# A change to a kernel

A Trainium2 kernel in raw Bass. Each change is traced through the code before it is run; then its result is given, and at the end why.

## The inputs

From the reference program:

~~~python
D_MODEL = 2048
BATCH = 1
SEQ = 256
DEPTH = 2
GRID_W = 64
CTX_LEN = 256
N_MIXERS = 2
N_RET_LAYERS = (DEPTH + 1) // 2
N_ATTN_LAYERS = DEPTH // 2
RET_HEADS = 8
RET_DK = D_MODEL // RET_HEADS
RET_DV = 2 * RET_DK
RET_CHUNK = 128
RET_QK_W = RET_HEADS * RET_DK
RET_V_W = RET_HEADS * RET_DV
RET_IN = 2 * RET_QK_W + 2 * RET_V_W
ATTN_HEADS = 16
ATTN_KV_HEADS = 4
ATTN_HEAD_DIM = D_MODEL // ATTN_HEADS
ATTN_GROUP = ATTN_HEADS // ATTN_KV_HEADS
WINDOW = 128
ATTN_BLOCK = 128
ATTN_Q_W = ATTN_HEADS * ATTN_HEAD_DIM
ATTN_KV_W = ATTN_KV_HEADS * ATTN_HEAD_DIM
ATTN_IN = 2 * ATTN_Q_W + 2 * ATTN_KV_W
ROPE_BASE = 10000.0
EPS = 1e-6
NEG_INF = -1e30
DEPTH_2 = 1
MEM_LEN = 256
HEAD_DIM = 128
MOBA_HEADS = 8
MOBA_BLOCK = 256
MOBA_TOPK = 3
MOBA_Q_CHUNK = 16
DIL_CONFIGS = ((128, 1), (512, 4), (2048, 16))
DIL_HEADS_PER_GROUP = 4
MEM_HEADS = 4
MEM_HEAD_DIM = 256
ROPE_THETA = 10000.0
RMS_EPS = 1e-6
NEG = -1e30
N_BRANCH = 3
W_A = MOBA_HEADS * HEAD_DIM
def setup_inputs(seed=0):
    out = dict(first_inputs(seed))
    for name, value in second_inputs(seed + 1).items():
        if name != "x":
            out[name + "_2"] = value
    return out
def setup_inputs(seed=0):
    import zlib
    import numpy as np
    out = dict(_drawn_inputs(seed))
    spreads = {}
    factors = {'ada_b': 5.337,
     'ret_norm_gain': 2.804,
     'attn_q_gain': 8.0,
     'attn_k_gain': 8.0,
     'attn_sink': 8.0,
     'norm_in_g_2': 6.421,
     'norm_mem_g_2': 8.0}
    for name, (base, spread) in spreads.items():
        noise = np.random.default_rng([zlib.crc32(name.encode()), seed]).standard_normal(out[name].shape)
        drawn = base * np.exp(spread * noise) if base else spread * noise
        out[name] = __import__('jax').numpy.asarray(drawn.astype(out[name].dtype))
    for name, factor in factors.items():
        out[name] = (out[name] * factor).astype(out[name].dtype)
    return out
~~~

## The kernel

This version passes the check below. Parts that the changes do not touch are left out, as marked.

~~~python
from contextlib import ExitStack
import numpy as np
import concourse.bass as bass
from concourse import mybir
F32, F32R, BF16 = mybir.dt.float32, mybir.dt.float32r, mybir.dt.bfloat16
ALU, ACT = mybir.AluOpType, mybir.ActivationFunctionType
AX = mybir.AxisListType
P = 128
D_MODEL = 2048
KT = D_MODEL // P
L = 256
T = 2 * L
DEPTH = 2
RET_HEADS, RET_DK, RET_DV = 8, 256, 512
RET_Q, RET_V = RET_HEADS * RET_DK, RET_HEADS * RET_DV
ATTN_HEADS, ATTN_KV, HEAD = 16, 4, 128
# ... lines 17 to 39 left out
LAT, SIDE, BOTH = slice(0, L), slice(L, T), slice(0, T)
def columns(sizes):
    at, out = 0, {}
# ... lines 43 to 59 left out
        at, n = TABLES[name]
# ... lines 61 to 108 left out
    def tile(what, name, n0, k_tiles=KT):
# ... lines 110 to 225 left out
    def up(self, *what, by=1):
        self.n += by
        self.values[what] = self.n
        return self.sem, by
    def at(self, *what):
        return self.sem, self.known.get(what, 1)
    def now(self):
        return self.sem, self.n
class Banks:
# ... lines 235 to 245 left out
    def hold(self, *what):
        self.held.add(self.values[what][0])
# ... lines 248 to 253 left out
    def up(self, *what):
        return self.sems[self.of(*what)], 1
    def at(self, *what):
        b, n = self.known.get(what, (0, 1))
        return self.sems[b], n
SIGNALS = (
    "cond_act", "cond_done", "dve_step", "act_step", "tables_set", "ada_turned",
    "bias1", "squared", "sq_sum", "meaned", "rstd", "h_raw", "h_mod", "h_hi", "h_lo", "mv_turned",
# ... lines 262 to 279 left out
class Memory:
    def __init__(self, nc, ctx):
# ... lines 282 to 291 left out
        at = nc.sbuf_base
# ... lines 293 to 298 left out
        self.ones_mean = sb("ones_mean", [P, P])
        self.par = sb("par", [P, PARAMS_N])
        self.tab = sb("tab", [P, TABLES_N])
        self.sq = [sb(f"sq{i}", [P, T]) for i in range(2)]
        self.sq_sum = sb("sq_sum", [P, T])
# ... lines 304 to 317 left out
        at, sb = stage()
# ... lines 319 to 342 left out
        at, sb = stage()
# ... lines 344 to 362 left out
        at, sb = stage()
# ... lines 364 to 371 left out
        self.b_k, self.b_q = self.res[:, 3:6, SIDE], self.res[:, 0:3, SIDE]
        self.b_g = self.res[:, 15:16, SIDE]
        self.b_v = self.res[:, 6:9, SIDE].rearrange("p a (t b) -> p a t b", t=2)
        self.b_pt = self.res[:, 9:15, SIDE]
# ... lines 376 to 385 left out
    def kv(self, k):
        return self.h2_hi[:, k, SIDE].bitcast(F32)
    def param(self, name, k=0, n=None):
        at, size = PARAMS[name]
        return self.par[:, at + k:at + k + n] if n else self.par[:, at:at + size]
    def table(self, name):
        at, size = TABLES[name]
# ... lines 393 to 396 left out
    at = TABLES["diff"][0] + DIFF0 - P * mt + shift
# ... lines 398 to 402 left out
        slot, before = SLOT[c], BEFORE[c]
# ... lines 404 to 412 left out
def tensor_program(nc, m, s):
# ... lines 414 to 429 left out
    def tile(what, cols, k_tiles=KT, k0=0, acts=None):
        xh, xl = acts or ((m.h_hi, m.h_lo) if what[0] in ("qk", "g") else (m.h2_hi, m.h2_lo))
        out = bank(*what)[:, 0:cols.stop - cols.start]
        for first in range(0, k_tiles, 8):
            if what == ("mk", 0):
                pe.wait_ge(*s["h_lo"].at("mem", first + 7))
# ... lines 436 to 438 left out
            for k in range(first, first + 8):
                w = slice((k - first) * P, (k - first + 1) * P)
                mm = product(out, (wh[:, w], wl[:, w]), (xh[:, k0 + k, cols], xl[:, k0 + k, cols]),
                             k == 0, k == k_tiles - 1)
            mm.then_inc(s.mm, 1)
    def pair(what, c, cols, acts, k0=0):
# ... lines 445 to 447 left out
        for j in range(2):
            for k in range(4):
                w = slice(k * 2 * P + j * P, k * 2 * P + (j + 1) * P)
                mm = product(outs[j][:, 0:cols.stop - cols.start], (wh[:, w], wl[:, w]),
                             (xh[:, k0 + k, cols], xl[:, k0 + k, cols]), k == 0, k == 3)
        mm.then_inc(s.mm, 1)
    def values_banks(what, tiles):
        return [bank(*what, t) for t in range(tiles)]
    def values_chunk(what, outs, c):
        wh, wl = weights(WHERE[what][c])
        xh, xl = (m.h_hi, m.h_lo) if what[0] == "v" else (m.h2_hi, m.h2_lo)
        first = SIDE.start if what[0] in ("mv", "bv") else 0
        for t, out in enumerate(outs):
            for k in range(2):
                kk = 2 * c + k
                a, w = slice(first + t * P, first + (t + 1) * P), slice(k * 512, (k + 1) * 512)
                mm = product(out[:, :], (xh[:, kk, a], xl[:, kk, a]), (wh[:, w], wl[:, w]), kk == 0, kk == KT - 1)
        mm.then_inc(s.mm, 1)
    def ada_chunk(layer, n, c):
        if c == 0:
            bank("ada", layer, n)
            banks.hold("ada", layer, n)
        out, chunk = m.psum[banks.values["ada", layer, n][0]], WHERE["ada", layer, n][c]
        pe.wait_ge(s.raw[SLOT[chunk]], 16 * USE[chunk])
        for j in range(4):
            mm = pe.matmul(out[32 * j:32 * j + 32, 0:L], m.cond[:, 4 * c + j, :],
                           m.raw[SLOT[chunk]][:, j * L:(j + 1) * L], start=c == 0, stop=c == 3)
        mm.then_inc(s.mm, 1)
        if c == 3:
            banks.drop("ada", layer, n)
    def ada(layer, n):
        for c in range(4):
            ada_chunk(layer, n, c)
    def ada_turn(layer, n):
        out = bank("ada_t", layer, n)
        pe.wait_ge(*banks.at("ada", layer, n))
        part = m.part[GROUPS.index((layer, n)) % 2]
        for j in range(2):
            mm = pe.matmul(out[:, 2 * j:2 * j + 2], part[:, j * P:(j + 1) * P], ones_parts, start=True, stop=True)
        mm.then_inc(*s["ada_turned"].up(layer, n))
    def beside(h, *place):
        chunks, _, turned = BESIDE[h].get(place, ((), (), ()))
        for layer, n in turned:
            ada_turn(layer, n)
        for layer, n, c in chunks:
            ada_chunk(layer, n, c)
    def mean(what, cols):
        out = bank("mean", what)
        pe.wait_ge(*s["sq_sum"].at(what, KT - 1))
        pe.matmul(out[:, 0:cols.stop - cols.start], m.ones_mean[:, :], m.sq_sum[:, cols], start=True, stop=True
                  ).then_inc(*s["meaned"].up(what))
    pe.wait_ge(*s["cond_done"].at())
    ada(0, 0)
    ada(0, 8)
    ada_turn(0, 0)
    mean("mem", SIDE)
    ada_turn(0, 8)
    for n in range(8):
        tile(("mk", n), SIDE)
        beside("start", "mk", n)
    for n in range(2):
        outs = values_banks(("mv", n), 2)
        for t in range(2):
            banks.hold("mv", n, t)
        for c in range(8):
            values_chunk(("mv", n), outs, c)
            beside("start", "mv", n, c)
            if c == 3 and n == 0:
                mean("x0", BOTH)
        for t in range(2):
            banks.drop("mv", n, t)
    outs = values_banks(("v", 0), 4)
    for t in range(4):
        banks.hold("v", 0, t)
    for c in range(8):
        pe.wait_ge(*s["h_lo"].at(0, 2 * c + 1))
        values_chunk(("v", 0), outs, c)
        beside("start", "v", c)
    for t in range(4):
        banks.drop("v", 0, t)
    for h in range(RET_HEADS):
        last = h == RET_HEADS - 1
        for j in range(4):
            tile(("qk", h, j), BOTH)
            beside(h, "t", j)
        for j in range(2):
            tile(("g", h, j), BOTH)
            beside(h, "t", 4 + j)
        outs = [bank("s", h, i) for i in range(3)]
        pe.wait_ge(*s["roped"].at(h, 3))
        for mt in range(2):
            for dt in range(2):
                mm = pe.matmul(outs[mt][:, :], m.qk[:, 2 + dt, L + mt * P:L + (mt + 1) * P], m.qk[:, dt, :],
                               start=dt == 0, stop=dt == 1)
        mm.then_inc(*s["scored"].up(h, "ctx"))
        for mt in range(2):
            for dt in range(2):
                mm = pe.matmul(outs[2][:, mt * L:(mt + 1) * L], m.qk[:, 2 + dt, mt * P:(mt + 1) * P], m.qk[:, dt, LAT],
                               start=dt == 0, stop=dt == 1)
        mm.then_inc(*s["scored"].up(h, "lat"))
        def outputs_of_head():
            pe.wait_ge(*banks.at("s", h, 2))
# ... lines 550 to 562 left out
        tile(("g", h, 2), BOTH)
        beside(h, "t", 6)
        if not last:
            tile(("g", h, 3), BOTH)
# ... lines 567 to 579 left out
        else:
            outputs_of_head()
            tile(("g", h, 3), BOTH)
# ... lines 583 to 589 left out
        for n in range(KT // 2):
            pair(("ret_out", h, n), FIRST["ret_out", h] + n, BOTH, (m.o_hi, m.o_lo))
    ada_turn(1, 21)
    ada(1, 22)
    mean("x1", BOTH)
# ... lines 595 to 601 left out
    def norm(what, i):
        out = bank("norm", *what)
        pe.wait_ge(*s["squared"].at(*what))
# ... lines 605 to 640 left out
    tile(("ak", 0), BOTH)
    for n in range(1, ATTN_KV):
        tile(("ak", n), BOTH)
# ... lines 644 to 648 left out
    for kv in range(ATTN_KV):
        last = kv == ATTN_KV - 1
# ... lines 651 to 658 left out
        def next_q(h):
            if not last:
# ... lines 661 to 687 left out
        for n in range(KT // 2):
            if n == 2 and not last:
                q_means(kv + 1)
            pair(("attn_out", kv, n), FIRST["attn_out", kv] + n, LAT, (m.a_o_hi, m.a_o_lo))
    for n in range(2):
# ... lines 693 to 695 left out
        for c in range(8):
            if n == 0:
                pe.wait_ge(*s["h_lo"].at("x2", 2 * c + 1))
            values_chunk(("bv", n), outs, c)
            if (n, c) == (0, 1):
                mean("x2", LAT)
                out = bank("x2_means")
                for t in range(2):
                    mm = pe.matmul(out[:, t:t + 1], m.sq_sum[:, t * P:(t + 1) * P], m.ones_mean[:, 0:1], start=True, stop=True)
# ... lines 705 to 791 left out
    for n in range(KT):
        tile(("wo", n), SIDE)
    mean("x3", LAT)
def scalar_program(nc, m, s, d):
# ... lines 796 to 806 left out
    def ahead(what, n=2):
        weights_to(WHERE[what][n - 1])
    def done(what, n=2):
# ... lines 810 to 812 left out
    def square(what, k, x):
        if k == 0:
            act.activation(x[0], x[1], ACT.Square).then_inc(*s["squared"].up(what, 0))
            return
        if k > 2:
            act.wait_ge(*s["sq_sum"].at(what, k - 2))
        act.activation(x[0], x[1], ACT.Square).then_inc(*s["squared"].up(what, k))
    def sq_out(k, cols):
        return m.sq_sum[:, cols] if k == 0 else m.sq[k % 2][:, cols]
# ... lines 822 to 824 left out
        at = GROUPS.index((layer, n))
# ... lines 826 to 834 left out
    def h_mods(layer, k, h_t):
# ... lines 836 to 839 left out
        for side, c in ((0, LAT), (1, SIDE)):
# ... lines 841 to 848 left out
    def values(what, tiles, v, cols=slice(0, 512)):
        for t in range(tiles):
            act.activation(v[:, t, cols], psum(*what, t)[:, :], ACT.Copy).then_inc(*banks.up(*what, t))
    def tanh(what, out, cols=LAT):
        ahead(what)
        done(what)
        act.activation(out, psum(*what)[:, cols], ACT.Tanh, scale=0.5).then_inc(*s["tanh"].up(*what))
# ... lines 856 to 868 left out
    for k in range(KT):
        if k % 4 == 0:
            act.wait_ge(s.load[f"mem_in{k // 4}"], 16)
        square("mem", k, (sq_out(k, SIDE), m.mem_raw[:, k, :]))
    def tokens_in(i):
        act.dma_start(m.res[:, 4 * i:4 * i + 4, :], d["tokens_in"][:, 4 * i:4 * i + 4, :]).then_inc(s.load[f"tok{i}"], 16)
    def x0_squares(i):
        if i % 2 == 0:
            act.wait_ge(s.load[f"tok{i // 2}"], 16)
        for k in (2 * i, 2 * i + 1):
            square("x0", k, (sq_out(k, BOTH), m.res[:, k, :]))
    ada_part(0, 0)
    root(("mean", "mem"), s["meaned"].at("mem"), m.rstd[:, SIDE])
    tokens_in(0)
    ada_part(0, 8)
    for k in range(KT):
        act.wait_ge(*s["h_raw"].at("mem", k))
        act.activation(m.h2_hi[:, k, SIDE], m.mem_t[k % 4], ACT.Copy).then_inc(*s["h_hi"].up("mem", k))
# ... lines 887 to 896 left out
    for n in range(2):
        for c in range(8):
# ... lines 899 to 906 left out
            if n == 0 and c == 3:
                root(("mean", "x0"), s["meaned"].at("x0"), m.rstd[:, :])
# ... lines 909 to 935 left out
    for h in range(RET_HEADS):
        last = h == RET_HEADS - 1
# ... lines 938 to 942 left out
        for mt in range(2):
            act.wait_ge(*s["decay_arg"].at(h, mt))
            act.activation(m.decay[:, mt, SIDE], m.decay[:, mt, SIDE], ACT.Exp)
# ... lines 946 to 948 left out
        for j in range(3):
            tanh(("g", h, j), m.g[:, j, :], BOTH)
# ... lines 951 to 959 left out
        if not last:
            tanh(("g", h, 3), m.g[:, 3, :], BOTH)
# ... lines 962 to 972 left out
        else:
            squares_of_head()
            tanh(("g", h, 3), m.g[:, 3, :], BOTH)
# ... lines 976 to 980 left out
        for n in range(KT // 2):
            weights_to(FIRST["ret_out", h] + n)
            if last:
                for j in range(2):
                    k = 2 * n + j
                    act.wait_ge(*banks.at("ret_out", h, n, j))
                    square("x1", k, (sq_out(k, BOTH), m.res[:, k, :]))
    ada_part(1, 22)
    root(("mean", "x1"), s["meaned"].at("x1"), m.rstd[:, :])
# ... lines 990 to 1002 left out
    def norm_squares(what, i, x, source):
        act.wait_ge(*source)
        act.activation(m.nsq[i][:, :], x, ACT.Square).then_inc(*s["squared"].up(*what))
# ... lines 1006 to 1013 left out
        at = h % 2 * L
# ... lines 1015 to 1058 left out
    for kv in range(ATTN_KV):
        last = kv == ATTN_KV - 1
# ... lines 1061 to 1072 left out
        def next_q(h):
            if not last:
                ahead(("aq", kv + 1, h))
                q_square(kv + 1, h)
        def next_swap(n):
            if not last:
# ... lines 1079 to 1103 left out
        for n in range(KT // 2):
            weights_to(FIRST["attn_out", kv] + n)
            if n == 2 and not last:
                q_root(kv + 1)
            if last:
                for j in range(2):
                    k = 2 * n + j
                    act.wait_ge(*banks.at("attn_out", kv, n, j))
                    square("x2", k, (sq_out(k, LAT), m.res[:, k, LAT]))
                for j in range(2):
                    k = 2 * n + j
                    act.activation(m.h2_hi[:, k, SIDE], m.res[:, k, LAT], ACT.Identity,
                                   scale=m.param("in_gain", k, 1)).then_inc(*s["h_hi"].up("x2", k))
# ... lines 1117 to 1119 left out
    for n in range(2):
        for c in range(8):
            weights_to(FIRST["bv", n] + c)
            if (n, c) == (0, 2):
# ... lines 1124 to 1126 left out
                root(("mean", "x2"), s["meaned"].at("x2"), m.rstd[:, LAT])
# ... lines 1128 to 1136 left out
    act.dma_start(m.h2_hi[:, 0:8, SIDE].bitcast(F32), d["mem_kv"][:, 0:8, :]).then_inc(s.load["kv_in"], 16)
    act.dma_start(m.h2_hi[:, 8:16, SIDE].bitcast(F32), d["mem_kv"][:, 8:16, :]).then_inc(s.load["kv_in"], 16)
# ... lines 1139 to 1214 left out
        act.wait_ge(s.load["kv_in"], 32)
        if h:
            act.wait_ge(*s["pv"].at("me", h - 1, 1))
        for t in range(2):
            i = act.activation(m.m_v[:, t, :], m.kv(h + (8 + 4 * t)), ACT.Copy)
        i.then_inc(*s["v_set"].up("me", h))
        softmax(("me", h), m.b_s, L, m.b_numbers, None)
    def gate(p, name, j, before):
        if before:
            act.wait_ge(*s["merged"].at(*before))
        ahead((name, p, j))
        done((name, p, j))
        act.activation(m.sig[j], psum(name, p, j)[:, LAT], ACT.Tanh, scale=0.5).then_inc(*banks.up(name, p, j))
    for p in range(KT // 2):
        weights_to(FIRST["pb", p])
        for j in range(2):
            if p == 0:
                ahead(("gb", p, j))
                memory_turns(MEM_HEADS - 1) if j == 0 else memory_outputs(MEM_HEADS - 1)
            gate(p, "gb", j, (p - 1, "gm", j) if p else None)
        for j in range(2):
            weights_to(FIRST["pa", p, j])
            gate(p, "ga", j, (p, "gb", j))
            weights_to(FIRST["pm", p, j])
            gate(p, "gm", j, (p, "ga", j))
            act.wait_ge(*s["merged"].at(p, "gm", j))
            act.activation(m.h2_hi[:, 2 * p + j, SIDE], m.merged[j], ACT.Copy).then_inc(*s["m_hi"].up(2 * p + j))
    for n in range(KT):
        ahead(("wo", n))
        act.wait_ge(*banks.at("wo", n))
        square("x3", n, (sq_out(n, LAT), m.res[:, n, LAT]))
    root(("mean", "x3"), s["meaned"].at("x3"), m.rstd[:, LAT])
def vector_program(nc, m, s):
    dve = nc.vector
    banks = s.banks
    step = s["dve_step"]
    split = [0]
    def weights_to(c, count=SLOTS):
        while split[0] < min(Q[c] + count, len(SPLIT)) and NEEDS[SPLIT[split[0]]] <= c:
            n, raw = split[0], SPLIT[split[0]]
            split[0] += 1
            dve.wait_ge(s.hi, n + 1)
            slot = n % SLOTS
            dve.tensor_tensor(m.w_lo[slot][:, :], m.raw[SLOT[raw]][:, :], m.w_hi[slot][:, :].bitcast(F32), ALU.subtract
                              ).then_inc(s.lo, 1)
    def ahead(what, n=2):
        weights_to(WHERE[what][n - 1])
    def done(what, n=2):
# ... lines 1263 to 1276 stand in the diff
            k, x = 2 * n + j, psum("ada_t", layer, n)[:, 2 * j:2 * j + 2]
            if KT <= k < 2 * KT:
                i = dve.tensor_scalar(m.mod[layer][:, k, :], x, m.bias1[:, layer, k - KT:k - KT + 1],
                                      m.param(f"gain{layer}", k - KT, 1), ALU.add, op1=ALU.mult)
            else:
                i = dve.tensor_scalar(m.mod[layer][:, k, :], x, m.param(f"ada_b{layer}", k, 1), None, ALU.add)
        i.then_inc(*banks.up("ada_t", layer, n))
    def beside(h, *place):
        for layer, n in BESIDE[h].get(place, ((), (), ()))[2]:
            ada_add(layer, n)
    def reciprocal(what, x, key):
        dve.wait_ge(*banks.at(*what))
        dve.reciprocal(x, x).then_inc(*s["rstd"].up(*key))
    def h_raws(layer, c, h_t):
        if c >= 2:
            dve.wait_ge(*s["h_lo"].at(layer, 2 * c - 3))
        for k in (2 * c, 2 * c + 1):
            dve.tensor_tensor(h_t[k % 4], m.res[:, k, :], m.rstd[:, :], ALU.mult).then_inc(*s["h_raw"].up(layer, k))
    def h_lows(layer, c, h_t):
        for k in (2 * c, 2 * c + 1):
            dve.wait_ge(*s["h_hi"].at(layer, k))
            hi, lo = ((m.h_hi, m.h_lo), (m.h2_hi, m.h2_lo))[layer]
            dve.tensor_tensor(lo[:, k, :], h_t[k % 4], hi[:, k, :].bitcast(F32), ALU.subtract
                              ).then_inc(*s["h_lo"].up(layer, k))
    def rotate(what, x, swapped, cos, sin, own):
        dve.wait_ge(*own)
        dve.wait_ge(*s["swapped"].at(*what))
        dve.tensor_tensor(x, x, cos, ALU.mult)
        dve.tensor_tensor(swapped, swapped, sin, ALU.mult).then_inc(*step.up())
        dve.wait_ge(*step.now())
        dve.tensor_tensor(x, x, swapped, ALU.add).then_inc(*s["roped"].up(*what))
    def silu(what, g, cols=LAT):
        ahead(what)
        dve.wait_ge(*s["tanh"].at(*what))
        dve.scalar_tensor_tensor(out=g, in0=g, scalar=1.0, in1=psum(*what)[:, cols], op0=ALU.add, op1=ALU.mult
                                 ).then_inc(*banks.up(*what))
    dve.memset(m.eps[:, :], EPS).then_inc(*step.up("eps"))
    dve.memset(m.cond[:, :, :], 0.0).then_inc(*step.up("zero"))
    cond_in = m.param("cond").rearrange("p (k b) -> p k b", b=2)
    dve.wait_ge(s.load["par"], 16)
    dve.wait_ge(*step.at("zero"))
    dve.wait_ge(*s["cond_act"].at("tanh"))
    dve.scalar_tensor_tensor(out=m.cond_t[:, :, :], in0=m.cond_t[:, :, :], scalar=1.0, in1=cond_in, op0=ALU.add,
                             op1=ALU.mult).then_inc(*step.up())
    dve.wait_ge(*step.now())
    dve.tensor_scalar(m.cond[:, :, 0:2], m.cond_t[:, :, :], 0.5, None, ALU.mult).then_inc(*s["cond_done"].up())
    weights_to(0)
    logit = m.param("logit")
    lt = [x[:, :] for x in m.lt]
    dve.tensor_scalar(lt[0], logit, -1.0, None, ALU.mult).then_inc(*step.up())
    dve.wait_ge(*step.now())
    dve.tensor_tensor(lt[0], lt[0], logit, ALU.min).then_inc(*step.up("logit"))
    dve.wait_ge(*s["cond_act"].at("logit"))
    dve.tensor_scalar(lt[0], lt[1], 2.0, None, ALU.add).then_inc(*step.up())
    dve.wait_ge(*step.now())
    dve.reciprocal(lt[0], lt[0]).then_inc(*step.up())
    dve.wait_ge(*step.now())
    dve.tensor_tensor(lt[0], lt[0], lt[1], ALU.mult).then_inc(*step.up())
    dve.wait_ge(*step.now())
    dve.tensor_tensor(lt[2], lt[0], lt[0], ALU.mult).then_inc(*step.up())
    dve.wait_ge(*step.now())
    dve.tensor_scalar(lt[3], lt[2], 1.0 / (2 * LOG1P_TERMS - 1), None, ALU.mult).then_inc(*step.up())
    for n in range(LOG1P_TERMS - 2, 0, -1):
        dve.wait_ge(*step.now())
        dve.scalar_tensor_tensor(out=lt[3], in0=lt[3], scalar=1.0 / (2 * n + 1), in1=lt[2], op0=ALU.add, op1=ALU.mult
                                 ).then_inc(*step.up())
    dve.wait_ge(*step.now())
    dve.tensor_scalar(lt[3], lt[3], 1.0, -2.0, ALU.add, op1=ALU.mult).then_inc(*step.up())
    dve.wait_ge(*step.now())
    dve.tensor_tensor(lt[3], lt[3], lt[0], ALU.mult).then_inc(*step.up())
    dve.wait_ge(*step.now())
    dve.scalar_tensor_tensor(out=m.lg[:, :], in0=logit, scalar=0.0, in1=lt[3], op0=ALU.min, op1=ALU.add
                             ).then_inc(*step.up())
    dve.wait_ge(*step.now())
    dve.tensor_scalar(m.nlg[:, :], m.lg[:, :], -1.0, None, ALU.mult).then_inc(*step.up("nlg"))
    dve.memset(m.ones_mean[:, :], 1.0 / D_MODEL)
    dve.memset(m.ones_dv[:, :], 1.0 / RET_DV)
    dve.tensor_scalar(m.half_gain[:, :], m.param("ret_gain"), 0.5, None, ALU.mult).then_inc(*s["tables_set"].up())
# ... lines 1355 to 1362 stand in the diff
    dve.wait_ge(*s["rstd"].at("mem"))
    for i in range(4):
        ks = range(4 * i, 4 * i + 4)
        if i:
            dve.wait_ge(*s["h_lo"].at("mem", ks[0] - 1))
        for k in ks:
            dve.scalar_tensor_tensor(out=m.mem_t[k % 4], in0=m.mem_raw[:, k, :], scalar=m.param("mem_gain", k, 1),
                                     in1=m.rstd[:, SIDE], op0=ALU.mult, op1=ALU.mult).then_inc(*s["h_raw"].up("mem", k))
        for k in ks:
            dve.wait_ge(*s["h_hi"].at("mem", k))
            dve.tensor_tensor(m.h2_lo[:, k, SIDE], m.mem_t[k % 4], m.h2_hi[:, k, SIDE].bitcast(F32), ALU.subtract
                              ).then_inc(*s["h_lo"].up("mem", k))
        if i == 1:
            weights_to(WHERE["mk", 0][0], 1)
# ... lines 1377 to 1394 stand in the diff
                h_raws(0, 1, m.h_t0)
            beside("start", "mv", n, c)
            if n == 0 and c == 3:
                reciprocal(("mean", "x0"), m.rstd[:, :], ("x0",))
    h_lows(0, 0, m.h_t0)
    for c in range(8):
        weights_to(WHERE["v", 0][c])
        if c < 7:
            h_lows(0, c + 1, m.h_t0)
        if c < 6:
            h_raws(0, c + 2, m.h_t0)
        beside("start", "v", c)
    dve.wait_ge(s.load["tab"], 16)
    dve.wait_ge(s.load["kv_out"], 32)
    dve.wait_ge(s.load["rope0"], 16)
    def add_out(what, tile, sides, layer):
        for side in sides:
            cols = (LAT, SIDE)[side]
            i = dve.scalar_tensor_tensor(out=m.res[:, tile, cols], in0=psum(*what)[:, cols],
                                         scalar=m.mod[layer][:, 2 * KT + tile, side:side + 1], in1=m.res[:, tile, cols],
                                         op0=ALU.mult, op1=ALU.add)
        i.then_inc(*banks.up(*what))
    for h in range(RET_HEADS):
        last = h == RET_HEADS - 1
        fwd, bwd = h, h + RET_HEADS
        for j in range(4):
            what = ("qk", h, j)
            ahead(what)
            done(what)
            dve.tensor_scalar(m.qk[:, j, :], psum(*what)[:, :], RET_DK ** -0.5 if j < 2 else 1.0, None, ALU.mult
                              ).then_inc(*banks.up(*what))
            rotate((h, j), m.qk[:, j, LAT], m.tmp[j % 2][:, :], m.rope0[:, j % 2, :], m.rope0[:, 2 + j % 2, :],
                   banks.at(*what))
            beside(h, "t", j)
        for mt in range(2):
            dve.wait_ge(*s["roped"].at(h, 2 + mt))
            dve.tensor_scalar(m.tmp[mt][:, :], diff(m, mt, 0), m.nlg[:, bwd:bwd + 1], None, ALU.mult).then_inc(*step.up())
            dve.wait_ge(*step.now())
            dve.scalar_tensor_tensor(out=m.decay[:, mt, SIDE], in0=diff(m, mt, 0), scalar=m.lg[:, fwd:fwd + 1],
                                     in1=m.tmp[mt][:, :], op0=ALU.mult, op1=ALU.min).then_inc(*s["decay_arg"].up(h, mt))
        for mt in range(2):
            dve.wait_ge(*s["decay_exp"].at(h, mt))
            dve.tensor_tensor(m.decay[:, mt, LAT], m.decay[:, mt, LAT], m.tmp[mt][:, :], ALU.add
                              ).then_inc(*s["decay"].up(h, mt))
        for j in range(2):
            silu(("g", h, j), m.g[:, j, :], BOTH)
            beside(h, "t", 4 + j)
        dve.wait_ge(*s["scored"].at(h, "ctx"))
# ... lines 1443 to 1447 left out
        dve.tensor_tensor(m.s_lat[:, :, :], psum("s", h, 2)[:, :].rearrange("p (a b) -> p a b", a=2),
                          m.decay[:, :, SIDE], ALU.mult).then_inc(*banks.up("s", h, 2))
# ... lines 1450 to 1454 left out
                                     op0=ALU.mult, op1=ALU.mult).then_inc(*banks.up("o", h, j))
        def sums_of_head():
            dve.wait_ge(*s["o_squared"].at(h, 3))
            dve.tensor_tensor(m.qk[:, 0:4:2, :], m.qk[:, 0:4:2, :], m.qk[:, 1:4:2, :], ALU.add).then_inc(*step.up())
            dve.wait_ge(*step.now())
            dve.tensor_tensor(m.qk[:, 0, :], m.qk[:, 0, :], m.qk[:, 2, :], ALU.add).then_inc(*s["o_summed"].up(h))
        def normed_of_head():
            dve.wait_ge(*s["rstd"].at("o", h))
            dve.wait_ge(*banks.at("o", h, 3))
            for j in range(4):
                dve.tensor_tensor(m.g[:, j, :], m.g[:, j, :], m.o_rstd[:, :], ALU.mult).then_inc(*s["o_normed"].up(h, j))
            for j in range(4):
                dve.wait_ge(*s["o_hi"].at(h, j))
                dve.tensor_tensor(m.o_lo[:, j, :], m.g[:, j, :], m.o_hi[:, j, :].bitcast(F32), ALU.subtract
                                  ).then_inc(*s["o_lo"].up(h, j))
        silu(("g", h, 2), m.g[:, 2, :], BOTH)
        beside(h, "t", 6)
        if not last:
            silu(("g", h, 3), m.g[:, 3, :], BOTH)
            beside(h, "t", 7)
            sums_of_head()
            for j in range(4):
                gated_of_head(j)
            for c in range(8):
                weights_to(WHERE["v", h + 1][c])
                beside(h, "v", c)
                if c == 1:
                    reciprocal(("o_mean", h), m.o_rstd[:, :], ("o", h))
                if c == 2:
                    normed_of_head()
            beside(h, "end")
        else:
            sums_of_head()
            for j in range(3):
                gated_of_head(j)
            silu(("g", h, 3), m.g[:, 3, :], BOTH)
            beside(h, "t", 7)
            gated_of_head(3)
            ahead(("ada", 1, 20), 4)
            reciprocal(("o_mean", h), m.o_rstd[:, :], ("o", h))
            normed_of_head()
            beside(h, "end")
            ahead(("ada", 1, 21), 4)
            ada_add(1, 20)
        for n in range(KT // 2):
            weights_to(FIRST["ret_out", h] + n)
            dve.wait_ge(s.mm, FIRST["ret_out", h] + n + 1)
            if h == 0:
# ... lines 1503 to 1511 stand in the diff
    dve.memset(m.ones_head[:, :], 1.0 / HEAD).then_inc(*s["added"].up("ret", RET_HEADS - 1))
    dve.tensor_scalar(m.gains[:, 0:1], m.param("q_gain"), HEAD ** -0.5, None, ALU.mult)
    dve.tensor_copy(m.gains[:, 1:2], m.param("k_gain")).then_inc(*step.up("gains"))
    h_raws(1, 0, m.h_t1)
    h_lows(1, 0, m.h_t1)
    ada_add(1, 22)
    ada_add(1, 23)
    for c in range(8):
        if c < 7:
            h_raws(1, c + 1, m.h_t1)
            h_lows(1, c + 1, m.h_t1)
        weights_to(FIRST["av",] + c)
    dve.wait_ge(s.load["attn_tables"], 32)
    dve.wait_ge(*step.at("gains"))
    dve.wait_ge(*banks.at("ada_t", 1, 23))
    def tile_in(what, x, cols=LAT):
        ahead(what)
        done(what)
        dve.tensor_copy(x, psum(*what)[:, 0:cols.stop - cols.start]).then_inc(*banks.up(*what))
    def norm(what, i, x, latent, gain):
        dve.wait_ge(*banks.at("norm", *what))
        dve.reciprocal(m.nrstd[i][:, :], m.nrstd[i][:, :]).then_inc(*s["n_rstd"].up(*what))
        dve.wait_ge(*s["n_rstd"].at(*what))
        dve.scalar_tensor_tensor(out=x, in0=x, scalar=gain, in1=m.nrstd[i][:, :], op0=ALU.mult, op1=ALU.mult
                                 ).then_inc(*s["n_scaled"].up(*what))
        n = latent.shape[1]
        cos, sin = [m.rope1[:, j, :].unsqueeze(1).broadcast_to([P, n, L]) for j in range(2)]
        rotate(what, latent, m.nrstd[i][:, 0:n * L].rearrange("p (a b) -> p a b", b=L), cos, sin, s["n_scaled"].at(*what))
    def q_in(kv, h):
        ahead(("aq", kv, h))
        done(("aq", kv, h))
        dve.tensor_scalar(m.a_q[:, h, :], psum("aq", kv, h)[:, LAT], m.gains[:, 0:1], None, ALU.mult
                          ).then_inc(*s["q_in"].up(kv, h))
    def q_rotate(kv, n):
        cos, sin = [m.rope1[:, j, :].unsqueeze(1).broadcast_to([P, 2, L]) for j in range(2)]
        rotate(("aq", kv, n), m.a_q[:, 2 * n:2 * n + 2, :], m.nrstd[n][:, :].rearrange("p (a b) -> p a b", b=L), cos, sin,
               s["q_in"].at(kv, 2 * n + 1))
    def q_reciprocal(kv):
        dve.wait_ge(*banks.at("q_mean", kv))
        dve.reciprocal(m.q_rstd[:, :, :], m.q_rstd[:, :, :]).then_inc(*s["q_rstd"].up(kv))
    def k_norm(n):
        norm(("ak", n), n % 2, m.a_k[:, n, :], m.a_k[:, n:n + 1, LAT], m.gains[:, 1:2])
    def softmax(what, x, width, numbers, mask, sink, rstd=None):
        for qt in range(2):
            for a0 in range(0, width, 512):
                a1 = min(a0 + 512, width)
                dve.wait_ge(*s["scored"].at(*what, qt, a0))
                scored, here = psum("s", *what, qt, a0)[:, 0:a1 - a0], x[:, qt, a0:a1]
                if mask is None:
                    i = dve.tensor_copy(here, scored)
                elif rstd is None:
                    i = dve.tensor_tensor(here, scored, mask[:, qt, a0:a1], ALU.add)
                else:
                    i = dve.scalar_tensor_tensor(out=here, in0=scored, scalar=rstd[:, qt:qt + 1], in1=mask[:, qt, a0:a1],
                                                 op0=ALU.mult, op1=ALU.add)
# ... lines 1567 to 1578 left out
        if sink is not None:
            dve.tensor_tensor(total, total, es, ALU.add).then_inc(*step.up())
# ... lines 1581 to 1593 left out
    def x2_lows(c):
        for k in (2 * c, 2 * c + 1):
            dve.wait_ge(*banks.at("attn_out", ATTN_KV - 1, c, k % 2))
            dve.wait_ge(*s["h_hi"].at("x2", k))
            dve.scalar_tensor_tensor(out=m.h2_lo[:, k, SIDE], in0=m.res[:, k, LAT], scalar=m.param("in_gain", k, 1),
                                     in1=m.h2_hi[:, k, SIDE].bitcast(F32), op0=ALU.mult, op1=ALU.subtract
                                     ).then_inc(*s["h_lo"].up("x2", k))
# ... lines 1601 to 1604 left out
    tile_in(("ak", 0), m.a_k[:, 0, :], BOTH)
    for n in range(1, ATTN_KV):
        tile_in(("ak", n), m.a_k[:, n, :], BOTH)
# ... lines 1608 to 1610 left out
    q_in(0, 1)
    q_rotate(0, 0)
    q_in(0, 2)
    q_in(0, 3)
    q_rotate(0, 1)
    for kv in range(ATTN_KV):
        last = kv == ATTN_KV - 1
        if kv:
            dve.wait_ge(*s["exped"].at("a", kv - 1, 3))
        dve.tensor_copy(m.sinks[:, :], m.param("sink", kv * GROUP, GROUP)).then_inc(*s["sink_set"].up(kv))
        dve.wait_ge(*s["sink_set"].at(kv))
        def z(h):
            silu(("az", kv, h), m.a_g[:, h, :])
        def sc(h):
            softmax(("a", kv, h), m.a_s[h % 2], T, m.a_numbers[h % 2], m.mask1, m.sinks[:, h:h + 1], m.q_rstd[:, h, :])
        def pv(h):
            gated(("a", kv, h), 0, m.a_g[:, h, :], ("az", kv, h), m.a_o_hi[:, h, :], m.a_o_lo[:, h, :], ("a", kv, h), "o_lo")
        def next_q(h):
            if not last:
                q_in(kv + 1, h)
        z(0)
        if kv == 0:
            q_reciprocal(0)
        z(1)
        dve.wait_ge(*s["q_rstd"].at(kv))
        sc(0)
        z(2)
        sc(1)
        z(3)
        pv(0)
        sc(2)
        next_q(0)
        sc(3)
        next_q(1)
        pv(1)
        if not last:
            q_rotate(kv + 1, 0)
        next_q(2)
        pv(2)
        next_q(3)
        pv(3)
        if not last:
            q_rotate(kv + 1, 1)
        for n in range(KT // 2):
            weights_to(FIRST["attn_out", kv] + n)
            dve.wait_ge(s.mm, FIRST["attn_out", kv] + n + 1)
            for j in range(2):
                add_out(("attn_out", kv, n, j), 2 * n + j, (0,), 1)
# ... lines 1659 to 1666 stand in the diff
    behind = ()
    for n in range(2):
        for c in range(8):
            if n == 0 and c + 2 < 8:
                x2_lows(c + 2)
            weights_to(FIRST["bv", n] + c)
            if (n, c) == (0, 2):
                reciprocal(("x2_means",), m.x2_rstd[:, :], ("x2_means",))
                reciprocal(("mean", "x2"), m.rstd[:, LAT], ("x2",))
                dve.wait_ge(*s["rstd"].at("x2"))
            for k in X2_TILES[n, c]:
                dve.scalar_tensor_tensor(out=m.h_t2[k % 6], in0=m.res[:, k, LAT], scalar=m.param("in_gain", k, 1),
                                         in1=m.rstd[:, LAT], op0=ALU.mult, op1=ALU.mult).then_inc(*s["h_raw"].up(2, k))
            for k in behind:
                h2_low(k)
            behind = X2_TILES[n, c]
    for k in behind:
        h2_low(k)
    dve.wait_ge(s.load["block_tables"], 32)
    causal = m.mask2[:, 0:2 * L].rearrange("p (a b) -> p a b", a=2)
    dilated = m.mask2[:, 2 * L:].rearrange("p (a b) -> p a b", a=2)
    rope3 = [m.rope2[:, n, :].unsqueeze(1).broadcast_to([P, 3, L]) for n in range(2)]
    def scaled_in(what, x, scale):
        ahead(what)
        done(what)
        dve.tensor_scalar(x, psum(*what)[:, LAT], scale, None, ALU.mult).then_inc(*banks.up(*what))
    def moba_back(h):
        gated(("mo", h), 0, m.b_g[:, 0, :], ("mo_z", h), m.y_hi[:, Y_A + h, :], m.y_lo[:, Y_A + h, :], ("mo", h), "y_lo")
    def dilated_back(h):
        gated(("di", h), 0, m.b_g[:, 0, :], ("di_z", h), m.y_hi[:, Y_B + h, :], m.y_lo[:, Y_B + h, :], ("di", h), "y_lo")
    def memory_back(h):
        for n in range(2):
            y = Y_M + 2 * h + n
            gated(("me", h), n, m.m_g[:, n, :], ("me_z", h, n), m.y_hi[:, y, :], m.y_lo[:, y, :], ("me", h, n), "y_lo")
    for h in range(MOBA_HEADS):
        for name, x, scale, swapped in (("mo_k", m.b_k, 1.0, 4), ("mo_q", m.b_q, HEAD ** -0.5, 5)):
            scaled_in((name, h), x[:, 0, :], scale)
            rotate((name, h), x[:, 0, :], m.b_pt[:, swapped, :], m.rope2[:, 0, :], m.rope2[:, 1, :], banks.at(name, h))
        ahead(("mo_z", h))
        if h:
            moba_back(h - 1)
        silu(("mo_z", h), m.b_g[:, 0, :])
        softmax(("mo", h), m.b_s, L, m.b_numbers, causal, None)
    for h in range(DIL_HEADS):
        for n in range(3):
            scaled_in(("di_k", h, n), m.b_k[:, n, :], 1.0)
        if h == 0:
            moba_back(MOBA_HEADS - 1)
        rotate(("di_k", h), m.b_k, m.k_swp, *rope3, banks.at("di_k", h, 2))
        for n in range(3):
            scaled_in(("di_q", h, n), m.b_q[:, n, :], HEAD ** -0.5)
        rotate(("di_q", h), m.b_q, m.q_swp, *rope3, banks.at("di_q", h, 2))
        if h:
            dilated_back(h - 1)
        for n in range(3):
            scaled_in(("di_v", h, n), m.raw_v[:, n, :], 1.0)
        silu(("di_z", h), m.b_g[:, 0, :])
        dve.wait_ge(*s["mv_turned"].at("di", h, 2))
        softmax(("di", h), m.b_s, 3 * L, m.b_numbers, dilated, None)
    for h in range(MEM_HEADS):
        for n in range(2):
            if h == 0 and n == 1:
                dilated_back(DIL_HEADS - 1)
            scaled_in(("me_q", h, n), m.m_q[:, n, :], MEM_DIM ** -0.5)
        if h:
            memory_back(h - 1)
        for n in range(2):
            silu(("me_z", h, n), m.m_g[:, n, :])
        softmax(("me", h), m.b_s, L, m.b_numbers, None, None)
    def gate(p, name, j, of, first, before):
        z, what, key = m.sig[j], (name, p, j), (p, name, j)
        ahead(what)
        dve.wait_ge(*banks.at(*what))
        dve.scalar_tensor_tensor(out=z, in0=z, scalar=1.0, in1=psum(*of)[:, LAT], op0=ALU.add, op1=ALU.mult
                                 ).then_inc(*banks.up(*of))
        dve.wait_ge(*banks.at(*of))
        if first:
            dve.tensor_scalar(m.merged[j], z, 0.5, None, ALU.mult).then_inc(*s["merged"].up(*key))
        else:
            dve.wait_ge(*s["merged"].at(*before))
            dve.scalar_tensor_tensor(out=m.merged[j], in0=z, scalar=0.5, in1=m.merged[j], op0=ALU.mult, op1=ALU.add
                                     ).then_inc(*s["merged"].up(*key))
    for p in range(KT // 2):
        weights_to(FIRST["pb", p])
        for j in range(2):
            if (p, j) == (0, 1):
                memory_back(MEM_HEADS - 1)
            gate(p, "gb", j, ("pb", p, j), True, None)
        for j in range(2):
            weights_to(FIRST["pa", p, j])
            gate(p, "ga", j, ("pa", p, j), False, (p, "gb", j))
            weights_to(FIRST["pm", p, j])
            gate(p, "gm", j, ("pm", p, j), False, (p, "ga", j))
            k = 2 * p + j
            dve.wait_ge(*s["m_hi"].at(k))
            dve.tensor_tensor(m.h2_lo[:, k, SIDE], m.merged[j], m.h2_hi[:, k, SIDE].bitcast(F32), ALU.subtract
                              ).then_inc(*s["m_lo"].up(k))
    for n in range(KT):
# ... lines 1765 to 1776 stand in the diff
        m = Memory(nc, ctx)
        sync_program(nc, m, s, d)
# ... lines 1779 to 1784 stand in the diff
    from concourse.bass_utils import run_bass_kernel_spmd
    w = {k: np.asarray(v) for k, v in inputs.items()}
    stream = np.empty((CHUNKS, P, CHUNK), np.float32)
    for c, (_, name, layer, k0, nk, n0, nn) in enumerate(STREAM):
        block = w[name][layer][k0 * P:(k0 + nk) * P, n0:n0 + nn]
        stream[c].reshape(P, nk, nn)[...] = block.reshape(nk, P, nn).transpose(1, 0, 2)
    def features(v):
        return np.asarray(v).reshape(-1, P).T
    def every(v):
        return np.broadcast_to(np.asarray(v).reshape(1, -1), (P, np.size(v)))
    def tokens(x):
        return np.asarray(x)[0].T.reshape(KT, P, L).transpose(1, 0, 2)
    small = {
        "gain0": features(w["norm_gain"][0]), "gain1": features(w["norm_gain"][1]),
        "ada_b0": features(w["ada_b"][0]), "ada_b1": features(w["ada_b"][1]),
        "ret_gain": features(w["ret_norm_gain"][0]), "q_gain": features(w["attn_q_gain"][0]),
        "k_gain": features(w["attn_k_gain"][0]), "sink": every(w["attn_sink"][0]),
        "logit": every(np.concatenate([w["ret_decay_logit_fwd"][0], w["ret_decay_logit_bwd"][0]])),
        "cond": np.stack([features(w["c"][0]), features(w["c_ctx"])], 2).reshape(P, -1),
        "in_gain": features(w["norm_in_g_2"][0]), "mem_gain": features(w["norm_mem_g_2"]),
        "final_gain": features(w["norm_final_g_2"]),
        "sum_parts": np.stack([np.arange(P) % 32 == 0, np.arange(P) % 32 == 1], 1)}
    params = np.concatenate([small[n] for n in PARAMS], 1).astype(np.float32, copy=False)
    arrays = {"stream": stream, "params": np.ascontiguousarray(params),
              "tokens_in": np.ascontiguousarray(np.concatenate([tokens(w["x"]), tokens(w["ctx"])], 2)),
              "mem_in": np.ascontiguousarray(tokens(w["mem_2"])), **shape_constants()}
    def program(known):
        nc = bacc.Bacc("TRN2", target_bir_lowering=False, num_devices=1, dynamic_dma_scratch_size=1024)
        d = {k: nc.dram_tensor(k, a.shape, mybir.dt.from_np(a.dtype), kind="ExternalInput").ap() for k, a in arrays.items()}
        d["out"] = nc.dram_tensor("out", (P, KT, L), F32, kind="ExternalOutput").ap()
        d["mem_kv"] = nc.dram_tensor("mem_kv", (P, KT, L), F32, kind="Internal").ap()
        return nc, build(nc, d, known)
    _, known = program({})
    nc, again = program(known)
    assert known == again
    got = run_bass_kernel_spmd(nc, [arrays], core_ids=[0]).results[0]["out"]
    return np.ascontiguousarray(got.transpose(1, 0, 2).reshape(D_MODEL, L).T)[None]
~~~

## The check

Each version is built for the chip and then run in the instruction-level simulator with its race detector on. The run must end, and the outputs must be finite and agree with the reference within bounds. A version can fail by a data race, a semaphore race, a deadlock, NaN or inf, wrong values, a read of memory that it has not written, or a refusal by the build. The simulator fills memory that was never written with NaN and refuses most reads of bytes that still belong to an earlier tile.

## Change 1, to the kernel above

~~~diff
--- before.py
+++ after.py
@@ -1263,14 +1263,6 @@
         dve.wait_ge(s.mm, WHERE[what][n - 1] + 1)
     def psum(*what):
         return m.psum[banks.of(*what)]
-    def add_square(what, k, cols):
-        if k == 0:
-            return
-        dve.wait_ge(*s["squared"].at(what, k))
-        if k > 1:
-            dve.wait_ge(*s["sq_sum"].at(what, k - 1))
-        dve.tensor_tensor(m.sq_sum[:, cols], m.sq_sum[:, cols], m.sq[k % 2][:, cols], ALU.add
-                          ).then_inc(*s["sq_sum"].up(what, k))
     def ada_add(layer, n):
         dve.wait_ge(*s["ada_turned"].at(layer, n))
         for j in range(2):
@@ -1355,8 +1347,6 @@
     for layer in range(DEPTH):
         i = dve.tensor_scalar(m.bias1[:, layer, :], m.param(f"ada_b{layer}", KT, KT), 1.0, None, ALU.add)
     i.then_inc(*step.up("bias1"))
-    for k in range(KT):
-        add_square("mem", k, SIDE)
     dve.wait_ge(*step.at("bias1"))
     ada_add(0, 0)
     reciprocal(("mean", "mem"), m.rstd[:, SIDE], ("mem",))
@@ -1377,18 +1367,12 @@
     ada_add(0, 8)
     for n in range(8):
         ahead(("mk", n))
-        if n:
-            for k in (2 * n - 2, 2 * n - 1):
-                add_square("x0", k, BOTH)
         done(("mk", n))
         dve.tensor_copy(m.mem_k[:, n, :], psum("mk", n)[:, LAT]).then_inc(*banks.up("mk", n))
         beside("start", "mk", n)
     for n in range(2):
         for c in range(8):
             weights_to(WHERE["mv", n][c])
-            if n == 0 and c == 1:
-                for k in (KT - 2, KT - 1):
-                    add_square("x0", k, BOTH)
             if (n, c) == (1, 3):
                 dve.wait_ge(*s["rstd"].at("x0"))
                 h_raws(0, 0, m.h_t0)
@@ -1503,9 +1487,6 @@
                 dve.wait_ge(*banks.at("ada_t", 0, 16 + n))
             for j in range(2):
                 add_out(("ret_out", h, n, j), 2 * n + j, (0, 1), 0)
-            if last:
-                for j in range(2):
-                    add_square("x1", 2 * n + j, BOTH)
     ada_add(1, 21)
     reciprocal(("mean", "x1"), m.rstd[:, :], ("x1",))
     dve.wait_ge(*s["rstd"].at("x1"))
@@ -1659,8 +1640,6 @@
             if n == 2 and not last:
                 q_reciprocal(kv + 1)
             if last:
-                for j in range(2):
-                    add_square("x2", 2 * n + j, LAT)
                 if n == 3:
                     x2_lows(0)
     x2_lows(1)
@@ -1765,12 +1744,20 @@
         ahead(("wo", n))
         done(("wo", n))
         dve.tensor_tensor(m.res[:, n, LAT], psum("wo", n)[:, LAT], m.res[:, n, LAT], ALU.add).then_inc(*banks.up("wo", n))
-        add_square("x3", n, LAT)
     reciprocal(("mean", "x3"), m.rstd[:, LAT], ("x3",))
     dve.wait_ge(*s["rstd"].at("x3"))
     for k in range(KT):
         dve.scalar_tensor_tensor(out=m.res[:, k, LAT], in0=m.res[:, k, LAT], scalar=m.param("final_gain", k, 1),
                                  in1=m.rstd[:, LAT], op0=ALU.mult, op1=ALU.mult).then_inc(*s["final"].up(k))
+def pool_program(nc, m, s):
+    pool = nc.gpsimd
+    for what, cols in (("mem", SIDE), ("x0", BOTH), ("x1", BOTH), ("x2", LAT), ("x3", LAT)):
+        for k in range(1, KT):
+            pool.wait_ge(*s["squared"].at(what, k))
+            if k > 1:
+                pool.wait_ge(*s["sq_sum"].at(what, k - 1))
+            pool.tensor_tensor(m.sq_sum[:, cols], m.sq_sum[:, cols], m.sq[k % 2][:, cols], ALU.add
+                               ).then_inc(*s["sq_sum"].up(what, k))
 def build(nc, d, known):
     with ExitStack() as ctx:
         s = Signals(nc, ctx, known)
@@ -1779,6 +1766,7 @@
         tensor_program(nc, m, s)
         scalar_program(nc, m, s, d)
         vector_program(nc, m, s)
+        pool_program(nc, m, s)
         return s.found()
 def kernel(**inputs):
     import concourse.bacc as bacc
~~~

### Trace

1. The diff, hunk by hunk.
 - 1263: the DVE helper `add_square` goes. It waited on `squared`, waited on `sq_sum`, read `m.sq[k % 2]`, updated `m.sq_sum[:, cols]` and raised `sq_sum`.
 - 1355: the "mem" calls go (SIDE, k=0..15).
 - 1377: the "x0" calls go (BOTH, in pairs inside the `mk` loop, the last pair at `mv` 0, c=1).
 - 1503: the "x1" calls go (BOTH, in the last head's `ret_out` loop).
 - 1659: the "x2" calls go (LAT, last kv).
 - 1765: the "x3" call goes (LAT). A new `pool_program` does k=1..15 for mem, x0, x1, x2, x3 on `nc.gpsimd`.
 - 1779: `build` calls it after `vector_program`. No buffer, bank or semaphore is added.

2. Is the new instruction legal? `pool.tensor_tensor(m.sq_sum[:, cols], m.sq_sum[:, cols], m.sq[k % 2][:, cols], ALU.add)` has its operands from `sb("sq_sum", [P, T])` and `sb(f"sq{i}", [P, T])`. These are allocated from the SBUF base, with no PSUM operand. The Trainium skill's GPSIMD page bars that engine from PSUM only and names an elementwise `tensor_tensor` add as one of its operations, slower than VectorE. Shapes are [128, 256] for SIDE and LAT and [128, 512] for BOTH, equal on all three operands. In place at equal addresses, each element is read before its own result exists. Legal.

3. Semaphore values. `up` does `self.n += by` and records the value under its key; `at` reads `known`. For `sq_sum`, the old trace order was mem 1..15, x0 1..15, x1, x2, x3. The pool loop has the same order, so (mem,1)=1, (mem,15)=15, (x0,1)=16, (x1,1)=31, (x2,1)=46, (x3,15)=75. Tracing pool after ACT matters only for the first pass, where `at` returns 1; the second uses the complete table, and `assert known == again` sees identical ups. Could two engines now raise `sq_sum`? The only printed `up` on it was in `add_square`, which is gone, so the increments come from pool alone. `squared` is still raised by ACT in the printed lines. A pool wait is therefore met by one engine's ordered increments.

4. First trips for "mem". ACT k=0 writes `m.sq_sum[:, SIDE]` through `sq_out` and raises `squared`; k=1 writes `sq[1]`, k=2 writes `sq[0]`. Pool k=1 waits for `squared` at (mem,1), a count that includes the k=0 increment, so both inputs have landed. It adds and sets `sq_sum` to 1. Pool k=2 waits for squared (mem,2) and sq_sum ≥ 1. ACT k=3 rewrites `sq[1]` after `act.wait_ge(*s["sq_sum"].at(what, k - 2))`, that is (mem,1), the reader of `sq[1]`. Middle trip k=8: ACT waits for (mem,6), the last reader of `sq[0]`. Last, k=15: ACT waits for (mem,13); pool raises 15; PE `mean` waits for `sq_sum` at (mem,15). Every edge is present.

5. Pool on Pool. The GPSIMD page warns that consecutive Pool instructions do not synchronise the eight cores, and that a read of another core's partitions needs a wait. Here k=2 reads `sq_sum` written at k=1, same partitions, and `if k > 1: pool.wait_ge(*s["sq_sum"].at(what, k - 1))` waits on the completion semaphore. At k=1 of the next phase there is no such wait: does it race with k=15 of the previous one? Pool waits for squared (x0,1), raised by ACT after `root(("mean", "mem"), s["meaned"].at("mem"), ...)`, which PE raised after (mem,15). Ordered transitively.

6. Phase boundaries for ACT. x0 k=0 rewrites `sq_sum` BOTH, and k=1, 2 rewrite `sq` without a wait. The `x0_squares` call sites are left out, but `tokens_in(0)` and the h_hi loop come after the mem root. DVE forms h_raw "mem" only after `rstd` "mem", so ACT cannot have passed that loop before the mean was read. x1 k=0 comes after `root(("mean", "x0"), ...)`; x2 after root x1; x3 after root x2. For x2 there is a second PE read, `x2_means` on `m.sq_sum[:, t * P:...]`. DVE waits on its ACT result in `reciprocal(("x2_means",), ...)` at (0,2), far ahead of the x3 squares, which need `wo` results. ACT is the writer in all of these, as before; its edges did not come from DVE's adds as such but from `meaned`.

7. Deadlock. Pool waits only on ACT and on itself. ACT in a square phase waits on pool at k-2, whose input ACT has already issued. Phase order on ACT is mem, x0, x1, x2, x3, matching the pool tuple. The attention norm squares also raise `squared` between x1 and x2, with ACT and PE advancing without pool; pool then simply waits for (x2,1). DVE waits less than before. No cycle appears.

8. What ordering did DVE lose with the removed `squared` waits?
 - mem: DVE reads `m.mem_raw` with no load wait of its own. `reciprocal(("mean", "mem"), ...)` waits for ACT's root, which follows ACT's `mem_in` waits and all squares; then `dve.wait_ge(*s["rstd"].at("mem"))`. Covered.
 - x0: `h_raws(0, 0, m.h_t0)` reads `m.res`, after `dve.wait_ge(*s["rstd"].at("x0"))`. The token loads sit behind ACT's root x0. Covered, as are the later `add_out` writes to `m.res`.
 - x1: ACT reads `m.res` for its squares; the next DVE writes and the `ones_head` memset with its `added` signal follow `reciprocal(("mean", "x1"), ...)` and `rstd` x1. The memset cannot run ahead of an ACT access of the last head, since the root comes after all 16 squares.

9. At the x2 removal DVE keeps working before a root. At n=3 `x2_lows(0)` writes `h2_lo[:, k, SIDE]` after `dve.wait_ge(*s["h_hi"].at("x2", k))`. Does it touch anything ACT is still squaring? It only reads `m.res`, and ACT's square also only reads. DVE's own `add_out` for n=4..7 writes other tiles, each before ACT's square of it by `banks.at("attn_out", kv, n, j)`. `x2_lows` reads tiles that DVE itself wrote, with the explicit wait on `attn_out`. Closed.

10. x3: `wo` adds write `m.res[:, n, LAT]`, ACT squares after `banks.at("wo", n)`, and the final in-place scale overwrites `m.res` after `rstd` x3. That rests on root x3, then `meaned`, `sq_sum` 75, and the last square. All ACT reads precede it. DVE's later tiles never rewrite an earlier one.

11. Neighbours and values. No other printed line issues on `nc.gpsimd`; `sync_program` is left out, so use of that queue there cannot be seen. Port contention with VectorE is an exclusive lock by the Trainium skill's SBUF page, which costs time only. The fp32 summation order, k ascending, is unchanged.

12. Weighing. No fault was met. The riskiest access is pool's read-modify-write of `m.sq_sum` at k=1 of a phase, which has no `sq_sum` wait of its own. `pool.wait_ge(*s["squared"].at(what, k))` closes it, through ACT's earlier root on `meaned`. The remaining doubt lies in left-out lines. The forecast is that the version passes.

Verdict before the run: it passes the check (chance of passing: 92 in 100).

### Result

The version failed with a data race.

~~~text
RaceCondition: Single-core race (core 0)
READ(ones_mean) without proper synchronization with prior op WRITE(ones_mean) which is DVE instruction #24, but this READ is only synchronized with DVE instructions through #6.
Prior Instruction I-27288 : DVE Memset out=[dt.float32@ones_mean_set:[[128, 128], [1, 128]]] mode=Const constant=973078528 
Current Instruction I-2024 :  PE Matmult wait:S[s_sq_sum]>=15 out=[dt.float32@bank3_set:[[512, 128], [1, 256]]] in=[dt.float32@sq_sum_set+256:[[512, 128], [1, 256]], dt.float32@ones_mean_set:[[128, 128], [1, 128]]] start_tensor_calc=True stop_tensor_calc=True tile_size=(128, 128) tile_position=(0, 0)  update:S[s_meaned]++1
~~~

## Trying a fix

PE's matmul in `mean("mem", SIDE)` reads `ones_mean`, which DVE instruction #24, a Memset, writes. PE's only `sq_sum` wait there is for 15; it is synchronized with DVE only through #6. `memset(m.ones_mean)` has no increment of its own. Before the change the fifteen "mem" adds followed it on DVE, so `sq_sum` 15 also announced the constant. The removed `add_square("mem", k, SIDE)` loop carried that edge; `pool_program` now raises 15 after waiting only on ACT and itself. PE's earlier `cond_done` wait precedes the memset. PE needs a DVE signal later than #24. `tables_set`, on the `half_gain` instruction two lines after that memset, supplies it. One wait before the first mean covers the later means and `x2_means`, and through `meaned` restores ACT's ordering behind the `lt` chain.

~~~diff
--- before.py
+++ after.py
@@ -501,4 +501,5 @@
     ada(0, 8)
     ada_turn(0, 0)
+    pe.wait_ge(*s["tables_set"].at())
     mean("mem", SIDE)
     ada_turn(0, 8)
~~~

The wait puts the memset before every PE read of `ones_mean`. DVE reaches `tables_set` without waiting on any mean, and the old `sq_sum` 15 already required that progress, so no cycle is expected. In x1, x2 and x3 ACT's bank waits keep its ordering behind DVE. The printed code raises `tables_set` once, by one. The doubt is a left-out reader, such as one in `sync_program`, that relied on `sq_sum` coming from DVE. Chance of passing: 87 in 100.

The patched version passed the check.

The run confirms that PE's missing order behind DVE's constant was the fault and that no second one shows in the simulator; the patched version was not run on a chip. The patch cures it. The wait also takes in `ones_dv` and `half_gain`, as the wait for DVE's adds did before the change. The same wait inside `mean` would serve too. ACT's restored order was not tested alone.

## Why change 1 failed

A wait proves only what the engine that raises the semaphore has done, and what that engine waited for. `dve.memset(m.ones_mean[:, :], 1.0 / D_MODEL)` was protected by DVE's own later adds, not by the wait's value. As the memset carries no increment, an edge from it has to come through a later DVE increment, and change 1 left PE with none before this read.

A chip would be exposed too: the Trainium skill's overview says engines run in parallel and synchronise only through semaphores, and calls unsynchronised access a real hazard. Whether PE would read too early in a given run on a chip was not tested.

The trace in hindsight. Step 8 asked "What ordering did DVE lose with the removed `squared` waits?" and followed only DVE's lost waits. It never asked what PE and ACT had learned about DVE from the moved increment. Step 4 closed with "Every edge is present" after checking `sq` and `sq_sum` only. The other operand of the same matmul, `m.ones_mean[:, :]`, was never visited.

The printed code was enough to raise the question. `ada_turn(0, 0)`, which comes before `mean("mem", SIDE)`, prints a wait on `banks.at("ada", layer, n)` and none on a later DVE step. What ACT had waited for by then lies partly in left-out lines, so it is the message, with its DVE instruction #6 against #24, that settles it.

Step 12 ranked Pool's read-modify-write as the riskiest access; the real one was a constant's first read. Step 3's values stand: 15, 16, 31, 46, 75. Step 8's remark that the `ones_head` memset follows root x1 does not bear on this fault.

To carry over. When a semaphore's increment moves to another engine, list every wait on it and, for each read or write behind that wait, constants included, find what still orders the old engine's earlier conflicting accesses before it.
